# Explicit PSUM banks for the conv mean and key transposes, and an earlier ScalarE probability copy in the attention pipeline

A Trainium2 kernel in raw Bass, reviewed for correctness before it was run.

## The reference

~~~python
import jax, jax.numpy as jnp
from jax import lax
import numpy as np
D_MODEL = 1024
BATCH = 1
SEQ = 128
DEPTH = 2
DEC_BATCH = 1
DEC_SEQ = 256
PAST_LEN = 128
GRID_W = 64
D_CONV = 512
CONV_K = 31
N_HEADS = 8
QK_NOPE = 64
QK_ROPE = 32
QK_DIM = QK_NOPE + QK_ROPE
V_DIM = 64
Q_LORA = 256
KV_LORA = 128
N_GROUPS = 4
EXPERTS_PER_GROUP = 4
N_EXPERTS = N_GROUPS * EXPERTS_PER_GROUP
TOP_K_IN_GROUP = 2
D_EXPERT = 256
ROPE_BASE = 10000.0
Q_BLOCK = 128
EPS = 1e-6
IN_W = 2 * D_CONV + Q_LORA + KV_LORA + QK_ROPE + 2 * D_MODEL
kernel_name = 'hybrid_conv_mla_hmoe_diffusion_step'
def rms_norm(x, g):
    xf = x.astype(jnp.float32)
    y = xf * lax.rsqrt(jnp.mean(xf * xf, axis=-1, keepdims=True) + EPS)
    return (y * g.astype(jnp.float32)).astype(x.dtype)
def layer_norm(x, g, b):
    xf = x.astype(jnp.float32)
    mu = jnp.mean(xf, axis=-1, keepdims=True)
    var = jnp.mean(jnp.square(xf - mu), axis=-1, keepdims=True)
    y = (xf - mu) * lax.rsqrt(var + EPS)
    return (y * g.astype(jnp.float32) + b.astype(jnp.float32)).astype(x.dtype)
def axial_rope(x, rows, cols):
    half = QK_ROPE // 2
    nf = half // 2
    freqs = ROPE_BASE ** (-jnp.arange(nf, dtype=jnp.float32) / nf)
    def rot(xa, pos):
        ang = pos.astype(jnp.float32)[:, None] * freqs
        cos = jnp.cos(ang)[:, None, :]
        sin = jnp.sin(ang)[:, None, :]
        xf = xa.astype(jnp.float32)
        x1, x2 = xf[..., :nf], xf[..., nf:]
        return jnp.concatenate([x1 * cos - x2 * sin, x2 * cos + x1 * sin], axis=-1)
    out = jnp.concatenate([rot(x[..., :half], rows), rot(x[..., half:], cols)], axis=-1)
    return out.astype(x.dtype)
def rope_heads(x, rows, cols):
    return jnp.concatenate([x[..., :QK_NOPE], axial_rope(x[..., QK_NOPE:], rows, cols)], axis=-1)
def adaln(c_vec, w_ada, b_ada):
    mod = jax.nn.silu(c_vec) @ w_ada + b_ada
    return jnp.split(mod[:, None, :], 6, axis=-1)
def split_projection(proj):
    i0 = 2 * D_CONV
    i1 = i0 + Q_LORA
    i2 = i1 + KV_LORA
    i3 = i2 + QK_ROPE
    return proj[..., :i0], proj[..., i0:i1], proj[..., i1:i2], proj[..., i2:i3], proj[..., i3:]
def conv_module(conv_in, w_dw, b_dw, ln_g, ln_b, w_pw2):
    a, b = jnp.split(conv_in, 2, axis=-1)
    u = a * jax.nn.sigmoid(b)
    u = lax.conv_general_dilated(
        u, w_dw[:, None, :], window_strides=(1,), padding=[(CONV_K // 2, CONV_K // 2)],
        dimension_numbers=('NWC', 'WIO', 'NWC'), feature_group_count=D_CONV) + b_dw
    u = jax.nn.silu(layer_norm(u, ln_g, ln_b))
    return u @ w_pw2
def mla_queries(q_lat, q_lora_g, w_uq, q_norm_g):
    cq = rms_norm(q_lat, q_lora_g)
    q = (cq @ w_uq).reshape(cq.shape[0], cq.shape[1], N_HEADS, QK_DIM)
    return rms_norm(q, q_norm_g)
def mla_keys_values(ckv, krope, w_ukv, k_norm_g):
    bsz, length = ckv.shape[0], ckv.shape[1]
    kv = (ckv @ w_ukv).reshape(bsz, length, N_HEADS, QK_NOPE + V_DIM)
    k_nope, v = kv[..., :QK_NOPE], kv[..., QK_NOPE:]
    k_pe = jnp.broadcast_to(krope[:, :, None, :], (bsz, length, N_HEADS, QK_ROPE))
    k = rms_norm(jnp.concatenate([k_nope, k_pe], axis=-1), k_norm_g)
    return k, v
def attend(q, k, v):
    bsz, s = q.shape[0], q.shape[1]
    nb = s // Q_BLOCK
    qb = q.reshape(bsz, nb, Q_BLOCK, N_HEADS, QK_DIM).transpose(1, 0, 2, 3, 4)
    scale = QK_DIM ** -0.5
    def block(qi):
        sc = jnp.einsum('bqhd,bkhd->bhqk', qi, k).astype(jnp.float32) * scale
        p = jax.nn.softmax(sc, axis=-1).astype(v.dtype)
        return jnp.einsum('bhqk,bkhv->bqhv', p, v)
    o = lax.map(block, qb)
    return o.transpose(1, 0, 2, 3, 4).reshape(bsz, s, N_HEADS * V_DIM)
def hier_moe(h, w_group, b_group, w_expert, b_expert, w1, w3, w2):
    bsz, s, d = h.shape
    t = h.reshape(-1, d)
    g_logits = (t @ w_group + b_group).astype(jnp.float32)
    g_prob = jax.nn.softmax(g_logits, axis=-1)
    g_idx = jnp.argmax(g_logits, axis=-1)
    g_w = jnp.take_along_axis(g_prob, g_idx[:, None], axis=-1)
    e_logits = (t @ w_expert + b_expert).astype(jnp.float32).reshape(-1, N_GROUPS, EXPERTS_PER_GROUP)
    e_sel = jnp.take_along_axis(e_logits, g_idx[:, None, None], axis=1)[:, 0]
    e_prob = jax.nn.softmax(e_sel, axis=-1)
    top_v, top_i = lax.top_k(e_prob, TOP_K_IN_GROUP)
    top_v = top_v / jnp.sum(top_v, axis=-1, keepdims=True)
    ids = g_idx[:, None] * EXPERTS_PER_GROUP + top_i
    comb = jnp.sum(jax.nn.one_hot(ids, N_EXPERTS, dtype=jnp.float32) * (g_w * top_v)[..., None], axis=1)
    hid = jax.nn.silu(jnp.einsum('td,edf->tef', t, w1)) * jnp.einsum('td,edf->tef', t, w3)
    hid = hid * comb.astype(hid.dtype)[..., None]
    y = jnp.einsum('tef,efd->td', hid, w2)
    return y.reshape(bsz, s, d)
def trunk_layer(x, c_vec, lp, ctx_cache, pos):
    shift1, scale1, gate1, shift2, scale2, gate2 = adaln(c_vec, lp['w_ada'], lp['b_ada'])
    h = rms_norm(x, lp['norm1']) * (1 + scale1) + shift1
    conv_in, q_lat, kv_lat, k_rope, gates = split_projection(h @ lp['w_in'])
    conv_out = conv_module(conv_in, lp['conv_dw'], lp['conv_dw_b'], lp['conv_ln_g'], lp['conv_ln_b'], lp['w_pw2'])
    q = mla_queries(q_lat, lp['q_lora_norm'], lp['w_uq'], lp['q_norm'])
    ckv = rms_norm(kv_lat, lp['kv_lora_norm'])
    k, v = mla_keys_values(ckv, k_rope, lp['w_ukv'], lp['k_norm'])
    if ctx_cache is not None:
        rows, cols = pos
        q = rope_heads(q, rows, cols)
        k = rope_heads(k, rows, cols)
        k_ctx, v_ctx = mla_keys_values(ctx_cache[0], ctx_cache[1], lp['w_ukv'], lp['k_norm'])
        k = jnp.concatenate([k, k_ctx], axis=1)
        v = jnp.concatenate([v, v_ctx], axis=1)
    att = attend(q, k, v) @ lp['w_o']
    g_conv, g_att = jnp.split(jax.nn.sigmoid(gates), 2, axis=-1)
    x = x + gate1 * ((g_conv * conv_out + g_att * att) @ lp['w_out'])
    h2 = rms_norm(x, lp['norm2']) * (1 + scale2) + shift2
    x = x + gate2 * hier_moe(h2, lp['w_group'], lp['b_group'], lp['w_expert'], lp['b_expert'],
                             lp['w1'], lp['w3'], lp['w2'])
    return x, ckv, k_rope
def setup_inputs(seed: int = 0) -> dict:
    key = jax.random.key(seed)
    ks = jax.random.split(key, 32)
    def nrm(k, shape, scale=1.0):
        return jax.random.normal(k, shape, dtype=jnp.float32) * scale
    L = DEPTH
    return {
        'x_prompt': nrm(ks[0], (BATCH, SEQ, D_MODEL)),
        'x_sample': nrm(ks[1], (DEC_BATCH, DEC_SEQ, D_MODEL)),
        'cache_ckv': nrm(ks[2], (DEC_BATCH, DEPTH, PAST_LEN, KV_LORA)),
        'cache_krope': nrm(ks[3], (DEC_BATCH, DEPTH, PAST_LEN, QK_ROPE)),
        'c': nrm(ks[4], (DEC_BATCH, D_MODEL)),
        'c_ctx': nrm(ks[5], (D_MODEL,)),
        'w_ada': nrm(ks[6], (L, D_MODEL, 6 * D_MODEL), 0.5 * D_MODEL ** -0.5),
        'b_ada': nrm(ks[7], (L, 6 * D_MODEL), 0.01),
        'norm1': 1.0 + nrm(ks[8], (L, D_MODEL), 0.01),
        'w_in': nrm(ks[9], (L, D_MODEL, IN_W), D_MODEL ** -0.5),
        'q_lora_norm': 1.0 + nrm(ks[10], (L, Q_LORA), 0.01),
        'w_uq': nrm(ks[11], (L, Q_LORA, N_HEADS * QK_DIM), Q_LORA ** -0.5),
        'kv_lora_norm': 1.0 + nrm(ks[12], (L, KV_LORA), 0.01),
        'w_ukv': nrm(ks[13], (L, KV_LORA, N_HEADS * (QK_NOPE + V_DIM)), KV_LORA ** -0.5),
        'q_norm': 1.0 + nrm(ks[14], (L, QK_DIM), 0.01),
        'k_norm': 1.0 + nrm(ks[15], (L, QK_DIM), 0.01),
        'w_o': nrm(ks[16], (L, N_HEADS * V_DIM, D_MODEL), (N_HEADS * V_DIM) ** -0.5),
        'conv_dw': nrm(ks[17], (L, CONV_K, D_CONV), CONV_K ** -0.5),
        'conv_dw_b': nrm(ks[18], (L, D_CONV), 0.01),
        'conv_ln_g': 1.0 + nrm(ks[19], (L, D_CONV), 0.01),
        'conv_ln_b': nrm(ks[20], (L, D_CONV), 0.01),
        'w_pw2': nrm(ks[21], (L, D_CONV, D_MODEL), D_CONV ** -0.5),
        'w_out': nrm(ks[22], (L, D_MODEL, D_MODEL), D_MODEL ** -0.5),
        'norm2': 1.0 + nrm(ks[23], (L, D_MODEL), 0.01),
        'w_group': nrm(ks[24], (L, D_MODEL, N_GROUPS), D_MODEL ** -0.5),
        'b_group': nrm(ks[25], (L, N_GROUPS), 0.01),
        'w_expert': nrm(ks[26], (L, D_MODEL, N_EXPERTS), D_MODEL ** -0.5),
        'b_expert': nrm(ks[27], (L, N_EXPERTS), 0.01),
        'w1': nrm(ks[28], (L, N_EXPERTS, D_MODEL, D_EXPERT), D_MODEL ** -0.5),
        'w3': nrm(ks[29], (L, N_EXPERTS, D_MODEL, D_EXPERT), D_MODEL ** -0.5),
        'w2': nrm(ks[30], (L, N_EXPERTS, D_EXPERT, D_MODEL), D_EXPERT ** -0.5),
    }
def reference(x_prompt, x_sample, cache_ckv, cache_krope, c, c_ctx, w_ada, b_ada, norm1, w_in,
              q_lora_norm, w_uq, kv_lora_norm, w_ukv, q_norm, k_norm, w_o, conv_dw, conv_dw_b,
              conv_ln_g, conv_ln_b, w_pw2, w_out, norm2, w_group, b_group, w_expert, b_expert,
              w1, w3, w2):
    n_lat = x_sample.shape[1]
    n_rows = n_lat // GRID_W
    rows = jnp.repeat(jnp.arange(n_rows, dtype=jnp.int32), GRID_W)
    cols = jnp.tile(jnp.arange(GRID_W, dtype=jnp.int32), n_rows)
    c_ctx_vec = c_ctx[None, :]
    xp, xs = x_prompt, x_sample
    ckv_list, krope_list = [], []
    for l in range(DEPTH):
        lp = {
            'w_ada': w_ada[l], 'b_ada': b_ada[l], 'norm1': norm1[l], 'w_in': w_in[l],
            'q_lora_norm': q_lora_norm[l], 'w_uq': w_uq[l], 'kv_lora_norm': kv_lora_norm[l],
            'w_ukv': w_ukv[l], 'q_norm': q_norm[l], 'k_norm': k_norm[l], 'w_o': w_o[l],
            'conv_dw': conv_dw[l], 'conv_dw_b': conv_dw_b[l], 'conv_ln_g': conv_ln_g[l],
            'conv_ln_b': conv_ln_b[l], 'w_pw2': w_pw2[l], 'w_out': w_out[l], 'norm2': norm2[l],
            'w_group': w_group[l], 'b_group': b_group[l], 'w_expert': w_expert[l],
            'b_expert': b_expert[l], 'w1': w1[l], 'w3': w3[l], 'w2': w2[l],
        }
        xp, ckv_l, krope_l = trunk_layer(xp, c_ctx_vec, lp, None, None)
        ckv_list.append(ckv_l)
        krope_list.append(krope_l)
        xs, _, _ = trunk_layer(xs, c, lp, (cache_ckv[:, l], cache_krope[:, l]), (rows, cols))
    new_ckv = jnp.stack(ckv_list, axis=1)
    new_krope = jnp.stack(krope_list, axis=1)
    return (xp, xs, new_ckv, new_krope)
_drawn_inputs = setup_inputs
def setup_inputs(seed=0):
    import zlib
    import numpy as np
    out = dict(_drawn_inputs(seed))
    spreads = {}
    factors = {'cache_ckv': 4.982,
     'cache_krope': 8.0,
     'b_ada': 4.073,
     'norm1': 5.854,
     'q_lora_norm': 8.0,
     'kv_lora_norm': 5.912,
     'q_norm': 8.0,
     'k_norm': 8.0,
     'conv_dw_b': 8.0,
     'conv_ln_g': 8.0,
     'conv_ln_b': 8.0,
     'norm2': 5.724,
     'b_group': 8.0,
     'b_expert': 6.672}
    for name, (base, spread) in spreads.items():
        noise = np.random.default_rng([zlib.crc32(name.encode()), seed]).standard_normal(out[name].shape)
        drawn = base * np.exp(spread * noise) if base else spread * noise
        out[name] = __import__('jax').numpy.asarray(drawn.astype(out[name].dtype))
    for name, factor in factors.items():
        out[name] = (out[name] * factor).astype(out[name].dtype)
    return out
~~~

## The kernel before

This version passed the check below.

Parts that the change does not touch are left out, as marked.

~~~python
from contextlib import ExitStack
import numpy as np
import concourse.bass as bass
from concourse import mybir
F32 = mybir.dt.float32
I32 = mybir.dt.int32
F32R = mybir.dt.float32r
ALU = mybir.AluOpType
ACT = mybir.ActivationFunctionType
AX_X = mybir.AxisListType.X
P = 128
LAYERS = 2
D = 1024
KD = D // P
CTX, LAT, PAST = 128, 256, 128
TOK = CTX + LAT
TT = TOK // P
KEYS = TOK + PAST
KT = KEYS // P
GRID_W = 64
DC = 512
KC = DC // P
TAPS = 31
HALF = TAPS // 2
H, NOPE, ROPE, VD = 8, 64, 32, 64
QK = NOPE + ROPE
NF = ROPE // 4
QL, KVL = 256, 128
LAT_W = QL + KVL + ROPE
SMALL = 296
GROUPS, EPG = 4, 4
EXPERTS = GROUPS * EPG
FE = 256
EPS = 1e-6
U_CTX = HALF
U_LAT = HALF + CTX + HALF
U_W = U_LAT + LAT + HALF
Z_W = U_W - 2 * HALF
Z_LAT = CTX + HALF
UNIT = 2048
SLOTS = 6
ADA_UNITS = 6 * D * KD // UNIT
ADA_FIRST = 2 * D * KD // UNIT
ADA_COLS = UNIT // KD
FIRST_STEPS = ADA_FIRST // 2
GATE_ADAS = [(1, 1, 1, 1, 1, 1, 1, 2), (0, 1, 0, 1, 0, 1, 0, 1)]
ADA_LATE = 5 * D * KD // UNIT
ADA_AHEAD = 3
ADA_BANK = 7
QTOK = TOK // 4
COND_AT = 32 - 2
LAT_ADA = 3
NEXT_WOUT = (1, 1, 2, 0)
def pre_stream(l):
    ada = iter([("ada", n) for n in range(ADA_FIRST, ADA_LATE)])
    if l == 0:
        out = []
        for b in range(FIRST_STEPS):
            out += [("first", b), ("first", FIRST_STEPS + b)]
            if b == 0:
                out += [("lat", 0), ("glu", 0)]
            if b == 2:
                out.append(("lat", 1))
        for c in range(1, KC):
            out += [("glu", c), next(ada)]
        out += [("uq", 0), ("ukv", 0)]
    else:
        out = [next(ada) for _ in range(ADA_AHEAD)] + [("lat", 0), ("glu", 0), ("lat", 1), next(ada), next(ada)]
        for c in range(1, KC):
            out += [("glu", c), next(ada)]
        out += [("uq", 0), ("ukv", 0)]
    for c in range(KD):
        out += [("gate", c)] + [next(ada) for _ in range(GATE_ADAS[l][c])]
    nxt = iter(range(ADA_FIRST))
    for name in ("wo", "pw2"):
        for c in range(2):
            out += [(name, c), ("next", next(nxt))]
    for c in range(4):
        out.append(("wout", c))
        out += [("next", next(nxt)) for _ in range(NEXT_WOUT[c])]
    assert not list(nxt) and not list(ada)
    return out + [("late", n) for n in range(ADA_LATE, ADA_UNITS)]
PRE = [[e for e in pre_stream(l) if l < LAYERS - 1 or e[0] != "next"] for l in range(LAYERS)]
PRE_AT = [{e: n for n, e in enumerate(units)} for units in PRE]
PRE_UNITS = [len(units) for units in PRE]
PRE_BASE = [sum(PRE_UNITS[:l]) for l in range(LAYERS + 1)]
PAIR = 2
PAIRS = GROUPS // PAIR
PAIR_EXPERTS = PAIR * EPG
PAIR_UNITS = 3 * PAIR_EXPERTS
SPLIT = [e for e in PRE[0] if e[0] in ("lat", "glu", "gate", "wo", "pw2", "wout")]
SPLIT_AT = {e: n for n, e in enumerate(SPLIT)}
PRE_SPLITS = len(SPLIT)
EARLY_SPLITS = SPLIT_AT[("wo", 0)]
MOE_PLACES = 4
def place_of(n):
    if SPLIT_AT[("gate", 0)] <= n < EARLY_SPLITS:
        return (n - SPLIT_AT[("gate", 0)]) % 2
    return (n - EARLY_SPLITS + 2) % 3 if n >= EARLY_SPLITS else n % 3
def pair_stream():
    out = [("up", 0, 0), ("up", 0, 1)]
    for e in range(PAIR_EXPERTS - 1):
        out += [("up", e + 1, 0), ("up", e + 1, 1), ("down", e, 0)]
    return out + [("down", PAIR_EXPERTS - 1, 0)]
STREAM = pair_stream()
STREAM_AT = {e: n for n, e in enumerate(STREAM)}
_FIELDS = [("b_ada", 48), ("norm1", KD), ("norm2", KD), ("dw", KC * TAPS), ("dw_b", KC), ("ln_g", KC),
           ("ln_b", KC), ("q_lora", QL // P), ("kv_lora", 1), ("q_gain", 1), ("k_gain", 1),
           ("q_rope", ROPE), ("k_rope", ROPE),
           ("route_b", GROUPS + EXPERTS), ("route_w", KD * (GROUPS + EXPERTS)),
           ("cache_ckv", PAST), ("cache_kr", ROPE)]
FIELD = {}
NPAR = 0
for _n, _w in _FIELDS:
    FIELD[_n] = (NPAR, NPAR + _w)
    NPAR += _w
NR = GROUPS + EXPERTS
C_ID, C_ONE, C_TRI, C_SLOT, C_FOLD, C_ROPE, C_ORD, C_ADA = 0, 128, 256, 384, 512, 544, 544 + 64, 544 + 68
NCONST = C_ADA + 16
QUAD = 32
QUADS = P // QUAD
CONV_GLU = [6, 10, 10, 4]
CONV_GATES = [12, 8, 11, 8, 10, 5, 15, 15]
BACK_BANKS = (2, 3, 6, 7, 0, 1, 4, 5)
BACK_EARLY = 3
QUARTERS = 4
FIRST_BANKS, NEXT_BANKS = (4, 5, 0, 1), (4, 5, 4, 5)
def pair_steps(last):
    out = [("split", 3), ("gate", 0), ("split", 4), ("turn", 0), ("split", 5), ("split", 6)]
    for e in range(1, PAIR_EXPERTS - 1):
        out += [("gate", e), ("split", 3 * e + 4)]
        if e == EPG:
            out += [("sum", 0), ("sum", 1)]
        out += [("split", 3 * e + 5), ("turn", e)]
        if e == 2:
            out.append(("places", 0))
        out.append(("split", 3 * e + 6))
    out += [("gate", PAIR_EXPERTS - 1), ("split", PAIR_UNITS + 1), ("turn", PAIR_EXPERTS - 1)]
    out += [("gather", 0), ("gather", 1), ("split", PAIR_UNITS + 2), ("sum", 2), ("sum", 3), ("gather", 2),
            ("gather", 3), ("weights", 0)]
    return [(kind, n) for kind, n in out
            if not last or kind not in ("gather", "weights") and not (kind == "split" and n >= PAIR_UNITS)]
def adas_after(l, kind, c):
    n = PRE_AT[l][(kind, c)] + 1
    out = []
    while n < PRE_UNITS[l] and PRE[l][n][0] in ("ada", "next"):
        out.append(PRE[l][n])
        n += 1
    return out
LATT_AFTER = 2
HROW_EARLY = 5
SHIFT_ROWS = 32
SCORES = H * TT
TURN_LAG = 4
WEIGH_LAG = 6
STEPS = SCORES + WEIGH_LAG
PROBS = 7
TURNED = 4
SCORE_BANKS = (0, 1, 2)
TURN_BANKS = (3, 4, ADA_BANK)
WO_AHEAD = {SCORES + 1: 0, SCORES + 2: 1, SCORES + 4: 2, STEPS - 1: 3}
VAR_STEPS = (3, 5, 7, 9)
VAR_BANK = 6
def score_of(i):
    p, t, a = i // (2 * TT), i % (2 * TT) // 2, i % 2
    return 2 * p + a, t
def attention_steps():
    out = []
    for i in range(STEPS):
        if i == VAR_STEPS[0]:
            out.append(("var", 0))
        if i < SCORES:
            out.append(("scores", i))
        if 0 <= i - TURN_LAG < SCORES:
            out.append(("turn", i - TURN_LAG))
        if i in VAR_STEPS[1:]:
            out.append(("var", VAR_STEPS.index(i)))
        n = i - WEIGH_LAG
        if n >= 0 and n % 2:
            out.append(("weigh", n // 2))
        if i in WO_AHEAD:
            out.append(("wo", WO_AHEAD[i]))
    return out
def pre_jobs():
    jobs = []
    def add(name, index, taker, bank=None):
        if bank is None:
            bank = add.next
            add.next = (add.next + 1) % add.banks
        jobs.append((name, index, bank, taker))
    add.next, add.banks = 0, ADA_BANK
    add("ss", 0, "act", BACK_BANKS[0])
    add("spread", 0, "dve", BACK_BANKS[0])
    for t in range(TT):
        add("lat", t, "dve", 4 + t)
    for c in range(KC):
        add("glu_a", c, "dve")
        add("glu_b", c, "act")
        if c == LATT_AFTER:
            for n in range(3):
                add("latT", n, "dve")
    for j in range(2 * TT):
        add("q", j, "act")
    for t in range(KT):
        add("k", t, "act")
        add("v", t, "act")
    for c in range(KD):
        add("gate", 2 * c, "act")
        add("gate", 2 * c + 1, "act")
        if c == KD - 2:
            for h in range(H):
                add("qT", h, "act")
    add("mean", 0, "dve")
    for h in range(H):
        add("kT", h, "act")
    for kind, n in attention_steps():
        if kind == "scores":
            add("s", n, "act", SCORE_BANKS[n % 3])
        elif kind == "turn":
            add("pT", n, "act" if n % 2 else "dve", TURN_BANKS[n % 3])
        elif kind == "var" and n == KC - 1:
            add("var", 0, "dve", VAR_BANK)
        elif kind == "weigh" and n % TT == TT - 1:
            add("oT", n // TT, "dve", 5 + n // TT % 2)
    add.next, add.banks = 0, ADA_BANK
    for c in range(KD):
        add("wo", c, "dve")
    add("srow", 0, "act")
    for c in range(KD):
        add("pw2", c, "dve")
    for c in range(KD):
        if c == KD - 1:
            add("lrow", 0, "act", 2)
        add("wout", c, "dve", c % 2)
        if 2 <= c < HROW_EARLY + 2:
            add("hrow", c - 2, "dve", 5 + c % 2)
    add("ss", 1, "act", 3)
    add("lg", 0, "dve", 4)
    for c in range(HROW_EARLY, KD):
        add("hrow", c, "dve", 5 + c % 2 if c < KD - 1 else 0)
    add("rank", 0, "dve", 3)
    return jobs
JOBS = pre_jobs()
JOB = {(n, i): k for k, (n, i, _, _) in enumerate(JOBS)}
FULL_JOBS = [j for j in JOBS if j[0] != "o"]
FULL = {(n, i): k for k, (n, i, _, _) in enumerate(FULL_JOBS)}
TAKEN = {}
for _who in ("act", "dve"):
    for _k, (_n, _i, _, _) in enumerate([j for j in JOBS if j[3] == _who]):
        TAKEN[(_n, _i)] = (_who, _k)
ADA_PARTS = {"ada": (ADA_FIRST, ADA_LATE), "late": (ADA_LATE, ADA_UNITS), "next": (0, ADA_FIRST)}
def batches_before(l, kind):
    return FIRST_STEPS + 3 * l + {"ada": 0, "next": 1, "late": 2 if l < LAYERS - 1 else 1}[kind]
N_TAKEN = {who: sum(j[3] == who for j in JOBS) for who in ("act", "dve")}
def build(nc, wpre, wmoe, x0, cond, par_in, const_in, x_out, ckv_out, kr_out):
    ctx = ExitStack()
    with ctx:
        def sem(name):
            return ctx.enter_context(nc.semaphore(name))
        def up32(n):
            return (n + 31) // 32 * 32
        where = [up32(nc.sbuf_base)]
        names = set()
        def place(name, n, dt=F32, at=None):
            assert name not in names
            names.add(name)
            if at is None:
                at = region(n)
            return nc.alloc_sbuf_tensor_at(name, [P, n], dt, offset=at)[:, :]
        def region(n):
            at = where[0]
            where[0] = up32(at + 4 * n)
            return at
        def v3(a, c):
            return a.rearrange("p (c n) -> p c n", c=c)
        ring = place("ring", SLOTS * UNIT)
        x = v3(place("x", KD * TOK), KD)
        par = place("par", NPAR)
        const = place("const", NCONST)
        cond_sb = v3(place("cond_sb", KD * 2), KD)
        condp = v3(place("condp", KD * (2 * COND_AT + 2)), KD)
        ada_rows_at = region(ADA_COLS)
        ada_rows = place("ada_rows", ADA_COLS, at=ada_rows_at)
        places_sum = place("places_sum", PAIR * P, F32R, at=ada_rows_at)
        assert PAIR * P <= ADA_COLS
        mod = v3(place("mod", 48 * 2), 48)
        amp = place("amp", 2 * KD * 2).rearrange("p (w c s) -> p w c s", w=2, c=KD)
        rs_at = region(Z_W)
        rs = place("rs", Z_W, at=rs_at)
        rms_flat = place("rms_rows", TT * P, F32R, at=rs_at)
        rms_rows = v3(rms_flat, TT)
        exo = v3(place("exo", TT * 5, at=rs_at + 4 * TT * P), TT)
        assert TT * P + TT * 5 <= Z_W
        kr_at = region(KT * ROPE)
        kr = v3(place("kr", KT * ROPE, at=kr_at), KT)
        route_rows = place("route_rows", KT * ROPE, at=kr_at)
        krg = v3(place("krg", KT * ROPE), KT)
        small = place("small", SMALL)
        eps = place("eps", 2)
        counts = place("counts", 2 * LAYERS + 1, I32)
        rounds, before = counts[0:1, 0:LAYERS], counts[0:1, LAYERS:2 * LAYERS + 1]
        h_hi_at = region(KD * TOK)
        h_hi = v3(place("h_hi", KD * TOK, F32R, at=h_hi_at), KD)
        probsT = v3(place("probsT", TURNED * TOK, at=h_hi_at + 4 * (KD - TURNED) * TOK), TURNED)
        h_lo = v3(place("h_lo", KD * TOK, F32R), KD)
        XW = TOK + 2
        gates_at = region(2 * KD * TOK + 2 * KD)
        xa = v3(place("xa", KD * XW, at=gates_at + 4 * KD * TOK), KD)
        lrow = place("lrow", XW, at=gates_at)
        counting = place("counting", 2 * P, F32R, at=gates_at + 4 * 2 * TOK)
        gates = v3(place("gates", 2 * KD * TOK, at=gates_at), 2 * KD)
        h = gates[:, 0:KD, :]
        conv_at = region(KC * (U_W + Z_W) + 16)
        hrow_lo = v3(place("hrow_lo", TT * D, F32R, at=conv_at), TT)
        srow = v3(place("srow", 2 * P, F32R, at=conv_at + 4 * TT * D), 2)
        assert TT * D + 2 * P <= KC * (U_W + Z_W) + 16
        u = v3(place("u", KC * U_W, at=conv_at), KC)
        z = v3(place("z", KC * Z_W, at=up32(conv_at + 4 * KC * U_W)), KC)
        cT_hi = v3(place("cT_hi", KC * TOK, F32R, at=conv_at), KC)
        v_at = region(KT * H * VD)
        v = v3(place("v", KT * H * VD, at=v_at), KT)
        q_at = region(TT * H * QK)
        q = place("q", TT * H * QK, at=q_at).rearrange("p (t h d) -> p t h d", t=TT, h=H)
        k_at = region(KT * H * QK)
        k = place("k", KT * H * QK, at=k_at).rearrange("p (t h d) -> p t h d", t=KT, h=H)
        o_at = q_at + 4 * UNIT
        assert o_at + 4 * UNIT <= k_at + 4 * KT * H * QK
        places_at = region(4 * UNIT)
        qT = v3(place("qT", H * TOK, at=places_at), H)
        kT = v3(place("kT", H * KEYS, at=places_at + 4 * H * TOK), H)
        w_hi = [place(f"w_hi{n}", UNIT, F32R, at=places_at + 4 * 2 * UNIT * n) for n in range(2)]
        w_lo = [place(f"w_lo{n}", UNIT, F32R, at=places_at + 4 * (2 * n + 1) * UNIT) for n in range(2)]
        w_hi.append(place("w_hi2", UNIT, F32R, at=o_at))
        w_lo.append(place("w_lo2", UNIT, F32R, at=q_at))
        w_hi.append(place("w_hi3", UNIT, F32R, at=v_at))
        w_lo.append(place("w_lo3", UNIT, F32R, at=h_hi_at + 4 * KD * TOK))
        work_at = region(3 * TOK + 2 * TOK + KEYS + 1024)
        hrow_hi = v3(place("hrow_hi", TT * D, F32R, at=work_at), TT)
        shift_flat = place("shift_parts", KD * SHIFT_ROWS, F32R, at=work_at + 4 * TT * D)
        shift_parts = shift_flat.rearrange("p (b j n) -> p j b n", b=2, j=KD // 2)
# ... lines 341 to 418 left out
        ps = ctx.enter_context(nc.psum_tensor("ps", [P, 8, 512], F32))
# ... lines 420 to 636 left out
        def _(pe):
# ... lines 638 to 685 left out
            for l in range(LAYERS):
# ... lines 687 to 856 left out
                for c in range(KD):
# ... lines 858 to 864 left out
                    if c == KD - 2:
                        pe.wait_ge(qk_ready, l * 2 + 1)
                        turn_heads("qT", range(H))
                out = begin("mean")
                pe.wait_ge(conv_done, l + 1)
                product(out[:, 0:Z_W], [ones] * KC, [z[:, c, :] for c in range(KC)]).then_inc(psum_full, 1)
                pe.wait_ge(qk_ready, l * 2 + 2)
                turn_heads("kT", range(H))
                ada_columns(batches_before(l, "ada") + 1)
                def variance(c):
# ... lines 875 to 880 left out
                def scores(i):
                    hd, t = score_of(i)
                    out = begin("s", i, source=("kT", hd))
                    keys = kT[0:QK, hd, 0:CTX] if t == 0 else kT[0:QK, hd, CTX:KEYS]
                    n = CTX if t == 0 else LAT + PAST
                    product(out[:, 0:n], [qT[0:QK, hd, t * P:(t + 1) * P]], [keys]).then_inc(psum_full, 1)
# ... lines 887 to 1185 left out
                    gather_first(i0)
                    for pair in range(PAIRS):
                        pair_round(pe.snap(i0 + pair) if pair else i0, pair == 0, pair == PAIRS - 1)
        @block.scalar
        def _(act):
            af = nc.scalar.activation
            count = [0]
            def chain(ins):
                count[0] += 1
                ins.then_inc(act_order, 1)
                act.wait_ge(act_order, count[0])
            def rewind():
                if count[0]:
                    act.sem_clear(act_order)
                    count[0] = 0
            act.wait_ge(loaded, 32)
            af(cond_sb[:, :, :], cond_sb[:, :, :], ACT.Silu).then_inc(cond_ready, 1)
            act.wait_ge(set_up, 1)
            for l in range(LAYERS):
                done = rounds_before(act, l)
                base = splits_before(act, l, done)
                base16 = landed16(act, done)
                af(lat_r[:, 0:1], eps[:, 0:1], ACT.Sqrt)
                act.wait_ge(x_loaded, 16)
                def hi(n):
                    make_hi(act, l, base, base16, n)
                def norm():
                    if l > 0:
                        act.wait_ge(split_used, base)
                        hi(0)
                    if l == 0:
                        for c in range(0, KD, 2):
                            af(h[:, c, :], x[:, c, :], ACT.Square).then_inc(sq_ready, 1 if c < KD - 2 else KD // 2 + 1)
                    else:
                        for c in range(KD):
                            act.wait_ge(x_moe, done * KD + (c + 1))
                            af(h[:, c, :], x[:, c, :], ACT.Square).then_inc(sq_ready, 1)
                    wait_full(act, l, "ss", 0)
                    af(rs[:, 0:QTOK], ps_of("ss", 0)[:, 0:QTOK], ACT.Sqrt, bias=eps[:, 0:1],
                       scale=1.0 / D).then_inc(taken["act"], 1)
                    hi(1 if l > 0 else 0)
                    for c in range(KD):
                        if l > 0 and c == 0 or l == 0 and c % 2 == 0:
                            act.wait_ge(layer_set, c // 2 + 1 if l == 0 else FIRST_STEPS + l)
                        act.wait_ge(xn_ready, l * KD + (c + 1))
                        for st, (a, b) in enumerate(((0, CTX), (CTX, TOK))):
                            m = af(h_hi[:, c, a:b], h[:, c, a:b], ACT.Identity, bias=mod[:, c, st:st + 1], scale=1.0)
                        m.then_inc(h_hi_done, 1)
                        if l == 0 and c == 1:
                            hi(1)
                        if c == 3:
                            hi(2)
                norm()
                hi(3)
                for t in range(TT):
                    wait_full(act, l, "lat", t)
                    src = ps_of("lat", t)
                    for n, (a, b) in enumerate(((0, QL), (QL, QL + KVL), (QL + KVL, QL + KVL + ROPE))):
                        dst = lat_ss[:, n * 3 + t:n * 3 + t + 1] if n < 2 else kr_ss[:, t:t + 1]
                        af(unused[:, t * LAT_W + a:t * LAT_W + b], src[:, a:b], ACT.Square, accum_out=dst)
                chain(af(unused[:, TT * LAT_W:TT * LAT_W + ROPE], pf("cache_kr"), ACT.Square, accum_out=kr_ss[:, TT:TT + 1]))
                af(lat_r[:, 0:3], lat_ss[:, 0:3], ACT.Sqrt, bias=eps[:, 0:1], scale=1.0 / QL)
                af(lat_r[:, 3:6], lat_ss[:, 3:6], ACT.Sqrt, bias=eps[:, 0:1], scale=1.0 / KVL).then_inc(lat_rms, 1)
                for c in range(KC):
                    wait_full(act, l, "glu_b", c)
                    if c >= 2:
                        wait_taken(act, l, "glu_a", c - 2)
                    af(sig[:, c % 2, :], ps_of("glu_b", c)[:, 0:TOK], ACT.Sigmoid).then_inc(taken["act"], 1)
                    hi(4 + c)
                n_sq = 0
                for j in range(2 * TT):
                    t, half = divmod(j, 2)
                    wait_full(act, l, "q", j)
                    if n_sq >= 2:
                        act.wait_ge(sq_summed, l * 10 + (n_sq - 1))
                    elif n_sq == 0:
                        wait_taken(act, l, "glu_a", KC - 1)
                    src = ps_of("q", j)[:, 0:H * QK // 2]
                    af(scratch[:, n_sq % 2, 0:H * QK // 2], src, ACT.Square).then_inc(squared, 1)
                    af(q[:, t, half * 4:half * 4 + 4, :], src.rearrange("p (h d) -> p h d", h=4), ACT.Copy
                       ).then_inc(taken["act"], 1)
                    n_sq += 1
                for t in range(KT):
                    wait_full(act, l, "k", t)
                    act.wait_ge(sq_summed, l * 10 + (n_sq - 1))
                    src = ps_of("k", t)
                    af(scratch[:, n_sq % 2, :], src, ACT.Square).then_inc(squared, 1)
                    af(k[:, t, :, 0:NOPE], src.rearrange("p (h d) -> p h d", h=H), ACT.Copy).then_inc(taken["act"], 1)
                    n_sq += 1
                    wait_full(act, l, "v", t)
                    af(v[:, t, :], ps_of("v", t), ACT.Copy).then_inc(taken["act"], 1)
                act.wait_ge(head_summed, l + 1)
                af(head_r[:, 0:24], head_ss[:, 0:24], ACT.Sqrt, bias=eps[:, 1:2], scale=1.0)
                af(head_r[:, 24:56], head_ss[:, 24:56], ACT.Sqrt, bias=eps[:, 0:1], scale=1.0 / QK).then_inc(head_rooted, 1)
                for c in range(2 * KD):
                    if c == 2 * (KD - 1):
                        for hd in range(H):
                            wait_full(act, l, "qT", hd)
                            af(qT[0:QK, hd, :], ps_of("qT", hd)[0:QK, 0:TOK], ACT.Identity, scale=pf("q_gain")[0:QK, :]).then_inc(taken["act"], 1)
                    wait_full(act, l, "gate", c)
                    af(gates[:, c, :], ps_of("gate", c)[:, 0:TOK], ACT.Sigmoid).then_inc(taken["act"], 1)
                    if c % 2 and 8 + c // 2 < EARLY_SPLITS:
                        hi(8 + c // 2)
                af(lat_r[:, 0:1], eps[:, 0:1], ACT.Exp)
                for hd in range(H):
                    wait_full(act, l, "kT", hd)
                    af(kT[0:QK, hd, :], ps_of("kT", hd)[0:QK, :], ACT.Identity, scale=pf("k_gain")[0:QK, :]).then_inc(taken["act"], 1)
                def soft(i):
                    hd, t = score_of(i)
                    n = CTX if t == 0 else LAT + PAST
                    if i >= PROBS:
                        wait_full(act, l, "pT", i - PROBS)
                    act.wait_ge(max_ready, l * SCORES + (i + 1))
                    af(probs[i % PROBS][:, 0:n], ps_of("s", i)[:, 0:n], ACT.Exp, bias=row_max[:, i:i + 1],
                       accum_out=row_sum[:, i:i + 1]).then_inc(taken["act"], 1)
                def copy_pT(i):
                    n = CTX if score_of(i)[1] == 0 else LAT + PAST
                    wait_full(act, l, "pT", i)
                    if i >= TURNED:
                        wait_weighed(act, l, (i - TURNED) // 2)
                    af(probsT[:, i % TURNED, 0:n], ps_of("pT", i)[:, 0:n], ACT.Copy).then_inc(taken["act"], 1)
                def oT_top(p):
                    wait_full(act, l, "oT", p)
                    af(oT_hi[:, p, :], ps_of("oT", p)[:, 0:TOK], ACT.Copy).then_inc(oT_hi_done, 1)
                for i in range(STEPS):
                    n = i - TURN_LAG - 1
                    if 0 <= n < SCORES and n % 2:
                        copy_pT(n)
                    if i < SCORES:
                        soft(i)
                    if i == SCORES // 4:
                        hi(EARLY_SPLITS)
                    n = i - WEIGH_LAG
                    if n >= 0 and n % (2 * TT) == 2 * TT - 1:
                        oT_top(n // (2 * TT))
                    if i == SCORES:
                        wait_taken(act, l, "var")
                        af(rs[:, :], rs[:, :], ACT.Sqrt, bias=eps[:, 0:1], scale=1.0 / DC).then_inc(dev_rooted, 1)
                    if i in (SCORES + 2, SCORES + 4):
                        hi(EARLY_SPLITS + (i - SCORES) // 2)
                act.wait_ge(z_normed, l + 1)
                for c in range(KC):
                    m = af(z[:, c, :], z[:, c, :], ACT.Silu, scale=pf("ln_g")[:, c:c + 1], bias=pf("ln_b")[:, c:c + 1])
                chain(m)
                for c in range(KC):
                    af(cT_hi[:, c, 0:CTX], z[:, c, 0:CTX], ACT.Copy)
                    af(cT_hi[:, c, CTX:TOK], z[:, c, Z_LAT:Z_W], ACT.Copy).then_inc(cT_hi_done, 1)
                hi(EARLY_SPLITS + 3)
                hi(EARLY_SPLITS + 4)
                wait_full(act, l, "srow")
                act.wait_ge(conv_act, l + 1)
                af(srow, v3(ps_of("srow")[:, 0:2 * P], 2), ACT.Copy).then_inc(taken["act"], 1)
                for c in range(KD):
                    act.wait_ge(sum_raw, l * KD + (c + 1))
                    af(h_hi[:, c, :], gates[:, c, :], ACT.Copy).then_inc(sum_hi_done, 1)
                    if c == KD // 2 - 1:
                        hi(EARLY_SPLITS + 5)
                for n in range(EARLY_SPLITS + 6, PRE_SPLITS):
                    hi(n)
                def rows_top(c):
                    wait_full(act, l, "hrow", c)
                    af(hrow_hi[:, :, c * P:(c + 1) * P], v3(ps_of("hrow", c)[:, 0:TOK], TT), ACT.Copy).then_inc(hrow_hi_done, 1)
                for c in range(KD):
                    if 3 <= c < HROW_EARLY + 3:
                        rows_top(c - 3)
                    if c == KD - 1:
                        wait_full(act, l, "lrow")
                        af(lrow, ps_of("lrow")[:, 0:XW], ACT.Copy).then_inc(taken["act"], 1)
                    wait_taken(act, l, "wout", c)
                    if c == KD - 1:
                        af(rms[:, 0:1], eps[:, 0:1], ACT.Sqrt)
                    af(h[:, c, :], x[:, c, :], ACT.Square).then_inc(sq_ready, 1)
                    if c == KD - 2:
                        af(counting, const[:, C_ONE:C_ONE + 2 * P], ACT.Copy)
                wait_full(act, l, "ss", 1)
                af(rms, ps_of("ss", 1)[:, 0:TT], ACT.Sqrt, bias=eps[:, 0:1], scale=1.0 / D).then_inc(taken["act"], 1)
                for c in range(HROW_EARLY, KD):
                    rows_top(c)
                act.wait_ge(routed, l + 1)
                n = passes(act, l)
                rewind()
                settle(act)
                def gathered(i, quarter, banks=NEXT_BANKS):
                    act.wait_ge(hg_full, i * QUARTERS + (quarter + 1))
                    af(hg_hi[:, 2 * quarter:2 * quarter + 2, :], v3(ps[:, banks[quarter], :], 2), ACT.Copy
                       ).then_inc(hg_hi_done, 1)
                def sums_placed(i):
                    act.wait_ge(ind_full, i + 1)
                    af(places_sum, ps[:, 3, 0:PAIR * P], ACT.Copy).then_inc(ind_taken, 1)
                def make_hi_of(i):
                    mbase = act.snap(splits_before(act, l, i) + PRE_SPLITS)
                    m16 = act.snap(landed16(act, i))
                    def hi(m):
                        act.wait_ge(w_landed[moe_slot(l, m)], m16 + turns_in(l, PRE_UNITS[l] + m))
                        act.wait_ge(split_used, mbase + (m - MOE_PLACES + 1))
                        af(w_hi[m % MOE_PLACES], slot(moe_slot(l, m)), ACT.Copy).then_inc(split_hi, 1)
                    return hi
                def pair_round(i, last):
                    hi = make_hi_of(i)
                    nxt = act.snap(i + 1)
                    ex0 = act.snap(i * PAIR_EXPERTS)
                    def places(_):
                        for b in range(PAIR):
                            act.wait_ge(pickT_full, i * PAIR + (b + 1))
                            af(pickT[b], ps[:, 4 + b, 0:TOK], ACT.Copy).then_inc(pickT_taken, 1)
                    def silu(e):
                        act.wait_ge(hid_full, ex0 + (e + 1))
                        if e == 0:
                            act.wait_ge(cwg_taken, i + 1)
                        if e >= 2:
                            act.wait_ge(hm_ready, ex0 + (e - 1))
                        af(hs[:, e % 2, :], ps[:, 2 + e % 2, 0:FE], ACT.Silu, scale=cwg[:, e // EPG, EPG:EPG + 1]).then_inc(silu_done, 1)
                    def hT(e):
                        act.wait_ge(hT_full, ex0 + (e + 1))
                        if e >= 2:
                            act.wait_ge(w2_done, ex0 + (e - 1))
                        af(hT_hi[:, e % 2, :, :], v3(ps[:, 6 + e % 2, 0:FE], 2), ACT.Copy).then_inc(hT_hi_done, 1)
                    def total(n):
                        b, half = divmod(n, 2)
                        if half == 0:
                            act.wait_ge(w2_half, i * PAIR + (b + 1))
                        else:
                            act.wait_ge(w2_done, ex0 + (b + 1) * EPG)
                        af(y_hi[b][:, half * 512:(half + 1) * 512], ps[:, half, :], ACT.Copy).then_inc(y_hi_done, 1)
                    for kind, n in pair_steps(last):
                        if kind == "gather":
                            if n == 0:
                                sums_placed(nxt)
                            gathered(nxt, n)
                        elif kind != "weights":
                            {"split": hi, "places": places, "gate": silu, "turn": hT, "sum": total}[kind](n)
                with act.Fori(0, n) as p:
                    i0 = act.snap(done + p * PAIRS)
                    hi = make_hi_of(i0)
                    hi(0)
                    sums_placed(i0)
                    hi(1)
                    for quarter in range(QUARTERS):
                        gathered(i0, quarter, FIRST_BANKS)
                    act.wait_ge(ex_in, l + 1)
                    af(exo, ex, ACT.Exp).then_inc(ex_out, PAIRS)
                    af(lat_r[:, 0:1], eps[:, 0:1], ACT.Silu)
                    hi(2)
                    for pair in range(PAIRS):
                        pair_round(act.snap(i0 + pair) if pair else i0, pair == PAIRS - 1)
        @block.vector
        def _(dve):
            vt = nc.vector.tensor_tensor
            vs = nc.vector.tensor_scalar
            stt = nc.vector.scalar_tensor_tensor
            copy = nc.vector.tensor_copy
# ... lines 1437 to 1474 left out
            for l in range(LAYERS):
# ... lines 1476 to 1671 left out
                assert sum(taps_done) == KC * TAPS
                wait_full(dve, l, "mean")
                for c in range(KC):
                    m = stt(z[:, c, :], ps_of("mean")[:, 0:Z_W], -1.0 / DC, z[:, c, :], ALU.mult, ALU.add)
                m.then_inc(taken["dve"], 1)
                wait_taken(dve, l, "mean")
                vt(u[:, :, HALF:HALF + Z_W], z[:, :, :], z[:, :, :], ALU.mult).then_inc(z_squared, 1)
                ada_finish(batches_before(l, "ada") + 1, mod[:, 2 * ADA_FIRST:2 * ADA_LATE, :],
# ... lines 1680 to 1706 left out
                for i in range(STEPS):
                    if i == VAR_STEPS[-1] + 1:
                        wait_full(dve, l, "var")
                        copy(rs[:, :], ps_of("var")[:, 0:Z_W]).then_inc(taken["dve"], 1)
                    n = i - TURN_LAG - 1
                    if 0 <= n < SCORES and n % 2 == 0:
                        copy_pT(n)
# ... lines 1714 to 2009 left out
def kernel(**inputs):
# ... lines 2011 to 2023 left out
    args = [nc.dram_tensor(n, a.shape, F32, kind="ExternalInput").ap() for n, a in arrays.items()]
    outs = [("x_out", (P, KD, TOK)), ("ckv_out", (LAYERS, P, CTX)), ("kr_out", (LAYERS, CTX, ROPE))]
    args += [nc.dram_tensor(n, s, F32, kind="ExternalOutput").ap() for n, s in outs]
# ... lines 2027 to 2031 left out
~~~

## The change

The change tightens the start and the steady state of the attention pipeline. The conv mean and the eight key transposes get chosen PSUM banks, so the first scores find banks 0 to 2 released by the earliest key heads. ScalarE then evacuates its odd transposed probability blocks in the same step in which TensorE turns them, one step sooner than before, so the weighting matmuls have their operand earlier.

~~~diff
--- before.py
+++ after.py
@@ -160,8 +160,9 @@
 TURN_BANKS = (3, 4, ADA_BANK)
 WO_AHEAD = {SCORES + 1: 0, SCORES + 2: 1, SCORES + 4: 2, STEPS - 1: 3}
 VAR_STEPS = (3, 5, 7, 9)
 VAR_BANK = 6
+MEAN_BANK, KEY_BANKS = 3, (0, 1, 2, 4, 5, 6, 4, 5)
 def score_of(i):
     p, t, a = i // (2 * TT), i % (2 * TT) // 2, i % 2
     return 2 * p + a, t
 def attention_steps():
@@ -209,11 +210,11 @@
         add("gate", 2 * c + 1, "act")
         if c == KD - 2:
             for h in range(H):
                 add("qT", h, "act")
-    add("mean", 0, "dve")
+    add("mean", 0, "dve", MEAN_BANK)
     for h in range(H):
-        add("kT", h, "act")
+        add("kT", h, "act", KEY_BANKS[h])
     for kind, n in attention_steps():
         if kind == "scores":
             add("s", n, "act", SCORE_BANKS[n % 3])
         elif kind == "turn":
@@ -1307,9 +1308,9 @@
                 def oT_top(p):
                     wait_full(act, l, "oT", p)
                     af(oT_hi[:, p, :], ps_of("oT", p)[:, 0:TOK], ACT.Copy).then_inc(oT_hi_done, 1)
                 for i in range(STEPS):
-                    n = i - TURN_LAG - 1
+                    n = i - TURN_LAG
                     if 0 <= n < SCORES and n % 2:
                         copy_pT(n)
                     if i < SCORES:
                         soft(i)
~~~

## The check

The check is the build for the chip, then a run in the instruction-level simulator with its race detector on. The run must end, and the outputs must be finite and agree with the reference within bounds. The ways it can end:

A. it passes
B. a data race: two accesses to the same memory (SBUF, PSUM or DRAM) that nothing orders, a PSUM bank conflict among them
C. a semaphore race: a wait that different increments can meet, or an increment or clear that is not ordered with a wait and can change what the wait sees
D. deadlock or hang: instructions wait on each other for ever, whether the build finds the cycle, the simulator stops, or the run times out
E. NaN or inf turns up in an output or on the way
F. wrong values: finite, but they differ from the reference by more than the check allows
G. a read of memory that was never written or still holds another tile's data, or an access out of bounds
H. the build refuses the kernel: no space, an operand or instruction that the hardware rules do not allow, or a check of the builder such as low-precision accumulation
I. the chip stops the program with an error

## The review, before the run

**Banks.** The rotation reaches `mean` at bank 0, after `qT` on 4,5,6,0,1,2,3,4 and the last two gates on 5,6.
- `mean` on bank 3 now follows `qT` 6.
- `kT` 0..5 on 0,1,2,4,5,6 follow `qT` 3, 4, 5, 7 and the last two gates. `kT` 6 and 7 follow `kT` 3 and 4.
- Scores 0, 1 and 2 follow `kT` 0, 1 and 2. Turn 0 on bank 3 follows `mean`, turn 1 on bank 4 follows `kT` 6, and `var` on bank 6 follows `kT` 5.
- Each take precedes the reuse in its engine's program, and `scores` still names `source=("kT", hd)`. The attention jobs have explicit banks and `add.next` is reset after them, so no later bank moves. The order of fulls is unchanged. This part looks safe.

**Take order on ScalarE.** This is the place to trust least. `TAKEN` numbers each engine's takes by their position in `JOBS`, and one counter, `taken["act"]`, serves both `soft` and the odd `copy_pT`. `attention_steps` emits `("scores", i)` before `("turn", i - TURN_LAG)`, so at odd i the job order is s(i), pT(i-4).

- Old loop: at even i, ScalarE ran `copy_pT(i-5)` and then `soft(i)`. The takes came as s(i-1), pT(i-5), s(i), exactly the job order.
- New loop: at odd i, it runs `copy_pT(i-4)` and then `soft(i)`. The takes come as pT(i-4), s(i), the reverse of the job order.

Let s(i) hold index k. A wait for s(i) asks for k+1, and the copy of pT(i-4) now delivers that before `soft(i)` has run. The first case is i=5: `copy_pT(1)` satisfies the wait for s(5). The same happens at every odd i through 23, in both layers.

**Who waits for s(i).**
- TensorE, reusing the score bank for s(i+3): its weigh at step i+2 has n = i-4 and needs pT(i-4). By the stale numbering that wait asks for k+2, which includes `soft(i)`. It precedes scores(i+3) and turn(i), so TensorE is covered by accident.
- VectorE: `soft` increments nothing except `taken["act"]`, and its `row_sum` must be applied before the turn, because `oT` has queries on the free axis and both `copy_pT` forms are plain copies. The VectorE normalisation must therefore wait for s(i) on this counter. Its code is not shown.
  - If it lags the maximum by one or two steps, nothing else orders it after `soft(i)` in the first case, i=5. Scores(i+1) and scores(i+2) depend only on s(i-2) and s(i-1), and `copy_pT(i-3)` depends only on turn(i-3) and an earlier weigh. VectorE would then read `row_sum[:, i]` while ScalarE may still be writing it.
  - With a lag of three steps after the maximum, scores(i+3) would order it through TensorE's weigh, and the version would pass.

**Deadlock.** At step i ScalarE waits for turn(i-4). TensorE reaches it after scores(i), which needs soft(i-3), and after the weigh at step i-2, which needs soft(i-4). Both come earlier in ScalarE's program. `wait_weighed` in `copy_pT(i-4)` asks for the weigh at step i-2. Normalisation of i-4 needs nothing from soft(i). No cycle found.

**Buffers.** `probs` has seven slots guarded by `wait_full(act, l, "pT", i - PROBS)`. `probsT` has four, guarded by `wait_weighed`. Neither guard changes.

**Tail.** For i at or above 24 there is no `soft`, so the orders agree again. Total takes per layer are unchanged, so layer 1 starts from a correct base.

**Shapes, numerics, build.** No operand, dtype or allocation changes. A premature read could also show as wrong values, but the unordered SBUF accesses are the root.

The strongest suspicion is not closed by any visible line: a reordered take under a positional counter, with VectorE as a likely victim.

A 0.27, B 0.55, C 0.04, D 0.04, E 0.02, F 0.03, G 0.03, H 0.01, I 0.01.

Forecast: B

## The result

The version failed with a data race.

~~~text
RaceCondition: Single-core race (core 0)
READ(small_65) without proper synchronization with prior op WRITE(small_65) which is Activation instruction #119, but this READ is only synchronized with Activation instructions through #118.
Prior Instruction I-7627 : ACT Activation wait:S[max_ready]>=6 out=[dt.float32@probs5_106_set:[[384, 128], [1, 384]], dt.float32@small_65_set+45:[[296, 128], [1, 1]]] in=[dt.float32@ps_set+1024:[[4096, 128], [1, 384]], dt.float32@small_65_set+21:[[296, 128], [1, 1]], 1, 0] func=ActivationFunctionType.Exp  update:S[psum_taken_by_act]++1
Current Instruction I-9834 : DVE Reciprocal wait:S[psum_taken_by_act]>=57 out=[dt.float32@small_65_set+45:[[296, 128], [1, 1]]] in=[dt.float32@small_65_set+45:[[296, 128], [1, 1]]]  update:S[sums_inverted]++1
~~~

## The repair

A later version passed the same check. Against the failing version:

~~~diff
--- before.py
+++ after.py
@@ -240,20 +240,25 @@
     for c in range(HROW_EARLY, KD):
         add("hrow", c, "dve", 5 + c % 2 if c < KD - 1 else 0)
     add("rank", 0, "dve", 3)
     return jobs
 JOBS = pre_jobs()
 JOB = {(n, i): k for k, (n, i, _, _) in enumerate(JOBS)}
 FULL_JOBS = [j for j in JOBS if j[0] != "o"]
 FULL = {(n, i): k for k, (n, i, _, _) in enumerate(FULL_JOBS)}
 TAKEN = {}
+def order_taken(job):
+    name, i = job[0:2]
+    if name == "pT" and job[3] == "act" and i + TURN_LAG < SCORES:
+        return JOB[("s", i + TURN_LAG)] - 0.5
+    return JOB[(name, i)]
 for _who in ("act", "dve"):
-    for _k, (_n, _i, _, _) in enumerate([j for j in JOBS if j[3] == _who]):
+    for _k, (_n, _i, _, _) in enumerate(sorted([j for j in JOBS if j[3] == _who], key=order_taken)):
         TAKEN[(_n, _i)] = (_who, _k)
 ADA_PARTS = {"ada": (ADA_FIRST, ADA_LATE), "late": (ADA_LATE, ADA_UNITS), "next": (0, ADA_FIRST)}
 def batches_before(l, kind):
     return FIRST_STEPS + 3 * l + {"ada": 0, "next": 1, "late": 2 if l < LAYERS - 1 else 1}[kind]
 N_TAKEN = {who: sum(j[3] == who for j in JOBS) for who in ("act", "dve")}
 def build(nc, wpre, wmoe, x0, cond, par_in, const_in, x_out, ckv_out, kr_out):
     ctx = ExitStack()
     with ctx:
         def sem(name):
~~~

## Why

**The two orders that parted.** One semaphore, `psum_taken_by_act`, counts the PSUM jobs that `JOBS` gives to ScalarE. `soft(i)` and the odd `copy_pT(n)` both end in `.then_inc(taken["act"], 1)`. A waiter finds its count in `TAKEN`, which numbers ScalarE's jobs by their place in `JOBS`. The numbers are right only while ScalarE runs those jobs in `JOBS` order.

`attention_steps` emits `("scores", i)` before `("turn", i - TURN_LAG)`. At an odd step i the job order is therefore s(i), pT(i-4). Before the change, `n = i - TURN_LAG - 1` made ScalarE run copy_pT(i-4) in step i+1, after soft(i) and before soft(i+1). That matched.

The change to `n = i - TURN_LAG` puts `copy_pT(n)` ahead of `soft(i)` in step i itself. The two takes swap at odd steps 5 to 23. `TAKEN` was left as it was.

**The arithmetic of the message.** ScalarE's takes in layer 0 before attention are:
- ss 1, glu_b 4, q 6, k and v 8, which makes 19;
- gate 16, qT 8, kT 8, which makes 51.

Scores 0 to 4 bring the count to 56. No odd turn falls among them, because the first, pT(1), belongs to step 5. By `TAKEN`, s(5) is the 57th take and pT(1) the 58th. In the failing program copy_pT(1) is the 57th and soft(5) the 58th.

The tool's message fits this. The Exp with `wait:S[max_ready]>=6` is soft(5) of layer 0. It reads bank 2 (`ps_set+1024`, `SCORE_BANKS[5 % 3]`) and writes the sum to `small_65_set+45`. The DVE Reciprocal works in place on that same column and waits only for `S[psum_taken_by_act]>=57`. copy_pT(1) meets that wait. It stands directly before soft(5) in ScalarE's program, which agrees with "only synchronized with Activation instructions through #118" against a write in #119.

**The repair.** `order_taken` gives a ScalarE pT job with `i + TURN_LAG < SCORES` the key `JOB[("s", i + TURN_LAG)] - 0.5`. `TAKEN` is then numbered over the list sorted by that key. pT(1) becomes the 57th take and s(5) the 58th, so by this numbering the Reciprocal's wait becomes 58, which only soft(5) can meet.

This is a cure, since the wait now covers the write it was meant to cover. The earlier copy is kept. pT(21) and pT(23) fall in steps 25 and 27, where there is no `soft`, so the repair leaves them in place. VectorE's numbers stay, because its jobs keep their `JOB` key. `JOBS` and `FULL` stay too, since TensorE's order did not change.

The bank choices `MEAN_BANK` and `KEY_BANKS` have nothing to do with the fault. The repair shown leaves them alone, and that version passed. Putting back `n = i - TURN_LAG - 1` would also restore the match, but gives up the earlier copy (not run).

**Not settled.** The tool stopped at its first report. The evidence does not show whether other waiters on s(i), such as TensorE reusing a score bank, also lost their order. The consumers of `sums_inverted` are in lines left out.

## On a chip

It could do harm: ScalarE and VectorE run independently, so the Reciprocal could start before the Exp has written `row_sum`, inverting a stale value, and the Exp could then put the raw sum over the result. This rests on the code and on the Trainium skill's architecture overview, which calls unsynchronised concurrent access to one memory a real hazard; no chip run is shown.

## The review in hindsight

The review was right, and named the cause as well as the letter. The deciding step compared the two orders of ScalarE's takes: "The takes came as s(i-1), pT(i-5), s(i), exactly the job order" for the old loop, then "the takes come as pT(i-4), s(i), the reverse of the job order" for the new one. It followed the offset to the trip "The first case is i=5: `copy_pT(1)` satisfies the wait for s(5)", and the message reports exactly that trip.

It also looked for a waiter with no other protection. From `soft` incrementing only `taken["act"]`, and from the plain copies after the turn, it inferred that VectorE's normalisation must wait on this counter. The Reciprocal on `small_65_set+45` is that waiter. It left open how far VectorE lags, which the left-out lines would have told.

The bank moves were traced and cleared, and the repaired version passes with them.

## What to carry to other kernels

When one semaphore counts several kinds of work on an engine and waiters compute their numbers from a job list, moving a piece of work past another counted piece in the engine's program must move it in the numbering too. After any shift of a pipeline offset, write out both orders for the first trips and compare them position by position. Totals that still agree do not show that the order does: one swapped pair of neighbours makes a wait one count too low, and the wait is met by the wrong instruction on the same engine.
